# Attention block: wider step groups with eight probability buffers, the prompt output moved after the maxima, and small vector scratch folded into the reciprocal buffer

A Trainium2 kernel in raw Bass, reviewed for correctness before it was run.

## The reference

~~~python
import math
import jax
import jax.numpy as jnp
from jax import lax
import numpy as np
D_MODEL = 1024
BATCH = 1
SEQ = 256
DEPTH = 2
DEC_BATCH = 1
DEC_SEQ = 1024
PAST_LEN = 256
GRID_W = 64
HEAD_DIM = 64
A_HEADS = 8
A_KV_HEADS = 2
A_GROUP = A_HEADS // A_KV_HEADS
A_WIDTH = A_HEADS * HEAD_DIM
B_HEADS = 4
B_QK_DIM = 32
B_V_DIM = 64
B_WIDTH = B_HEADS * B_V_DIM
C_HEADS = 4
C_DK = 32
C_DV = 64
C_WIDTH = C_HEADS * C_DV
GATE_RANK = 16
GLA_TAU = 16.0
CHUNK = 64
D_MIX = A_WIDTH + B_WIDTH + C_WIDTH
Q_BLOCK = 128
ROPE_THETA = 10000.0
EPS = 1e-6
IN_SIZES = (A_WIDTH, A_KV_HEADS * HEAD_DIM, A_KV_HEADS * HEAD_DIM,
            B_HEADS * 2 * B_QK_DIM, B_HEADS * 2 * B_QK_DIM, B_WIDTH,
            C_HEADS * C_DK, C_HEADS * C_DK, C_WIDTH, 2 * GATE_RANK, D_MIX)
IN_WIDTH = sum(IN_SIZES)
kernel_name = 'hybrid_diffusion_parallel_heads_step'
def rms_norm(x, g):
    xf = x.astype(jnp.float32)
    y = xf * lax.rsqrt(jnp.mean(xf * xf, axis=-1, keepdims=True) + EPS)
    return (y * g.astype(jnp.float32)).astype(x.dtype)
def split_heads(t, n_heads):
    b, l, _ = t.shape
    return t.reshape(b, l, n_heads, -1).transpose(0, 2, 1, 3)
def merge_heads(t):
    b, n, l, d = t.shape
    return t.transpose(0, 2, 1, 3).reshape(b, l, n * d)
def rope_1d(x, pos):
    half = x.shape[-1] // 2
    freq = ROPE_THETA ** (-jnp.arange(half, dtype=jnp.float32) / half)
    ang = pos.astype(jnp.float32)[:, None] * freq[None, :]
    cos, sin = jnp.cos(ang), jnp.sin(ang)
    xf = x.astype(jnp.float32)
    x1, x2 = xf[..., :half], xf[..., half:]
    return jnp.concatenate([x1 * cos - x2 * sin, x2 * cos + x1 * sin], axis=-1)
def rope_2d(x, pos_row, pos_col):
    d = x.shape[-1] // 2
    return jnp.concatenate([rope_1d(x[..., :d], pos_row), rope_1d(x[..., d:], pos_col)], axis=-1).astype(x.dtype)
def sweep_query_blocks(attend, q):
    lead = q.shape[:-2]
    lq, d = q.shape[-2], q.shape[-1]
    nb = lq // Q_BLOCK
    qb = jnp.moveaxis(q.reshape(*lead, nb, Q_BLOCK, d), -3, 0)
    ob = lax.map(attend, qb)
    return jnp.moveaxis(ob, 0, -3).reshape(*lead, lq, ob.shape[-1])
def gqa_attention(q, k, v):
    scale = q.shape[-1] ** -0.5
    def attend(qb):
        s = jnp.einsum('bkgqd,bksd->bkgqs', qb, k).astype(jnp.float32) * scale
        p = jax.nn.softmax(s, axis=-1).astype(v.dtype)
        return jnp.einsum('bkgqs,bksd->bkgqd', p, v)
    return sweep_query_blocks(attend, q)
def diff_attention(q, k, v, lam):
    scale = B_QK_DIM ** -0.5
    k1, k2 = k[..., :B_QK_DIM], k[..., B_QK_DIM:]
    lam32 = lam.astype(jnp.float32)
    def attend(qb):
        s1 = jnp.einsum('bhqd,bhsd->bhqs', qb[..., :B_QK_DIM], k1).astype(jnp.float32) * scale
        s2 = jnp.einsum('bhqd,bhsd->bhqs', qb[..., B_QK_DIM:], k2).astype(jnp.float32) * scale
        a = jax.nn.softmax(s1, axis=-1) - lam32 * jax.nn.softmax(s2, axis=-1)
        return jnp.einsum('bhqs,bhsd->bhqd', a.astype(v.dtype), v)
    return sweep_query_blocks(attend, q)
def gla_scan(q, k, v, g, s0):
    b, h, l, _ = q.shape
    n = l // CHUNK
    def to_chunks(t):
        return jnp.moveaxis(t.reshape(b, h, n, CHUNK, t.shape[-1]), 2, 0)
    mask = jnp.tril(jnp.ones((CHUNK, CHUNK), dtype=bool))
    def step(s, inp):
        qc, kc, vc, gc = inp
        cum = jnp.cumsum(gc, axis=-2)
        q_t = qc * jnp.exp(cum)
        k_t = kc * jnp.exp(-cum)
        a = jnp.where(mask, jnp.einsum('bhid,bhjd->bhij', q_t, k_t), 0.0)
        o = jnp.einsum('bhid,bhde->bhie', q_t, s) + jnp.einsum('bhij,bhje->bhie', a, vc)
        last = cum[..., -1:, :]
        s_new = jnp.exp(last)[..., 0, :, None] * s + jnp.einsum('bhjd,bhje->bhde', kc * jnp.exp(last - cum), vc)
        return s_new, o
    s_fin, o = lax.scan(step, s0, (to_chunks(q), to_chunks(k), to_chunks(v), to_chunks(g)))
    o = jnp.moveaxis(o, 0, 2).reshape(b, h, l, v.shape[-1])
    return o, s_fin
def gla_bidirectional(q, k, v, g_f, g_b, s_f0, s_b0):
    o_f, s_f = gla_scan(q, k, v, g_f, s_f0)
    flip = lambda t: jnp.flip(t, axis=2)
    o_b, s_b = gla_scan(flip(q), flip(k), flip(v), flip(g_b), s_b0)
    return o_f + flip(o_b), s_f, s_b
def trunk_layer(x, mod, lp, lam, lam_init, pos, ctx):
    (g_pre, g_post, w_in, w_out, a_q_gain, a_k_gain, b_out_gain,
     c_w_f, c_b_f, c_w_b, c_b_b, c_out_gain) = lp
    bsz, l, _ = x.shape
    f32 = jnp.float32
    shift, scale, gate = jnp.split(mod, 3, axis=-1)
    h = rms_norm(x, g_pre) * (1.0 + scale[:, None, :]) + shift[:, None, :]
    z = h @ w_in
    (a_q, a_k, a_v, b_q, b_k, b_v, c_q, c_k, c_v, c_lr, u) = jnp.split(
        z, np.cumsum(IN_SIZES)[:-1].tolist(), axis=-1)
    a_q = rms_norm(split_heads(a_q, A_HEADS), a_q_gain)
    a_k = rms_norm(split_heads(a_k, A_KV_HEADS), a_k_gain)
    a_v = split_heads(a_v, A_KV_HEADS)
    b_q = split_heads(b_q, B_HEADS)
    b_k = split_heads(b_k, B_HEADS)
    b_v = split_heads(b_v, B_HEADS)
    c_q = split_heads(c_q, C_HEADS).astype(f32) * (C_DK ** -0.5)
    c_k = split_heads(c_k, C_HEADS).astype(f32)
    c_v = split_heads(c_v, C_HEADS).astype(f32)
    g_f = split_heads(jax.nn.log_sigmoid((c_lr[..., :GATE_RANK] @ c_w_f + c_b_f).astype(f32)) / GLA_TAU, C_HEADS)
    g_b = split_heads(jax.nn.log_sigmoid((c_lr[..., GATE_RANK:] @ c_w_b + c_b_b).astype(f32)) / GLA_TAU, C_HEADS)
    if ctx is None:
        a_k_all, a_v_all, b_k_all, b_v_all = a_k, a_v, b_k, b_v
        s_f0 = jnp.zeros((bsz, C_HEADS, C_DK, C_DV), f32)
        s_b0 = jnp.zeros((bsz, C_HEADS, C_DK, C_DV), f32)
    else:
        pos_row, pos_col = pos
        ck_a, cv_a, ck_b, cv_b, cs_f, cs_b = ctx
        a_q = rope_2d(a_q, pos_row, pos_col)
        a_k = rope_2d(a_k, pos_row, pos_col)
        b_q = jnp.concatenate([rope_2d(b_q[..., :B_QK_DIM], pos_row, pos_col),
                               rope_2d(b_q[..., B_QK_DIM:], pos_row, pos_col)], axis=-1)
        b_k = jnp.concatenate([rope_2d(b_k[..., :B_QK_DIM], pos_row, pos_col),
                               rope_2d(b_k[..., B_QK_DIM:], pos_row, pos_col)], axis=-1)
        a_k_all = jnp.concatenate([ck_a.astype(a_k.dtype), a_k], axis=2)
        a_v_all = jnp.concatenate([cv_a.astype(a_v.dtype), a_v], axis=2)
        b_k_all = jnp.concatenate([ck_b.astype(b_k.dtype), b_k], axis=2)
        b_v_all = jnp.concatenate([cv_b.astype(b_v.dtype), b_v], axis=2)
        s_f0 = cs_f.astype(f32)
        s_b0 = cs_b.astype(f32)
    o_a = gqa_attention(a_q.reshape(bsz, A_KV_HEADS, A_GROUP, l, HEAD_DIM), a_k_all, a_v_all)
    o_a = o_a.reshape(bsz, A_HEADS, l, HEAD_DIM)
    o_b = rms_norm(diff_attention(b_q, b_k_all, b_v_all, lam), b_out_gain) * (1.0 - lam_init)
    o_c, s_f, s_b = gla_bidirectional(c_q, c_k, c_v, g_f, g_b, s_f0, s_b0)
    o_c = rms_norm(o_c.astype(x.dtype), c_out_gain)
    mixed = jnp.concatenate([merge_heads(o_a), merge_heads(o_b), merge_heads(o_c)], axis=-1) * jax.nn.silu(u)
    y = mixed @ w_out
    x_new = x + gate[:, None, :] * rms_norm(y, g_post)
    if ctx is None:
        return x_new, (a_k, a_v, b_k, b_v, s_f.astype(x.dtype), s_b.astype(x.dtype))
    return x_new, None
def setup_inputs(seed: int = 0) -> dict:
    key = jax.random.key(seed)
    ks = jax.random.split(key, 28)
    f32 = jnp.float32
    def nrm(k, shape, s):
        return jax.random.normal(k, shape, f32) * s
    return {
        'x_prompt': nrm(ks[0], (BATCH, SEQ, D_MODEL), 1.0),
        'x_sample': nrm(ks[1], (DEC_BATCH, DEC_SEQ, D_MODEL), 1.0),
        'c': nrm(ks[2], (DEC_BATCH, D_MODEL), 1.0),
        'cache_a_k': nrm(ks[3], (DEC_BATCH, DEPTH, A_KV_HEADS, PAST_LEN, HEAD_DIM), 1.0),
        'cache_a_v': nrm(ks[4], (DEC_BATCH, DEPTH, A_KV_HEADS, PAST_LEN, HEAD_DIM), 1.0),
        'cache_b_k': nrm(ks[5], (DEC_BATCH, DEPTH, B_HEADS, PAST_LEN, 2 * B_QK_DIM), 1.0),
        'cache_b_v': nrm(ks[6], (DEC_BATCH, DEPTH, B_HEADS, PAST_LEN, B_V_DIM), 1.0),
        'state_c_fwd': nrm(ks[7], (DEC_BATCH, DEPTH, C_HEADS, C_DK, C_DV), 1.0),
        'state_c_bwd': nrm(ks[8], (DEC_BATCH, DEPTH, C_HEADS, C_DK, C_DV), 1.0),
        'c_ctx': nrm(ks[9], (D_MODEL,), 1.0),
        'w_mod': nrm(ks[10], (DEPTH, D_MODEL, 3 * D_MODEL), D_MODEL ** -0.5),
        'b_mod': nrm(ks[11], (DEPTH, 3 * D_MODEL), 0.02),
        'g_pre': 1.0 + nrm(ks[12], (DEPTH, D_MODEL), 0.02),
        'g_post': 1.0 + nrm(ks[13], (DEPTH, D_MODEL), 0.02),
        'w_in': nrm(ks[14], (DEPTH, D_MODEL, IN_WIDTH), D_MODEL ** -0.5),
        'w_out': nrm(ks[15], (DEPTH, D_MIX, D_MODEL), D_MIX ** -0.5),
        'a_q_gain': 1.0 + nrm(ks[16], (DEPTH, HEAD_DIM), 0.02),
        'a_k_gain': 1.0 + nrm(ks[17], (DEPTH, HEAD_DIM), 0.02),
        'b_lambda_q1': nrm(ks[18], (DEPTH, B_QK_DIM), 0.1),
        'b_lambda_k1': nrm(ks[19], (DEPTH, B_QK_DIM), 0.1),
        'b_lambda_q2': nrm(ks[20], (DEPTH, B_QK_DIM), 0.1),
        'b_lambda_k2': nrm(ks[21], (DEPTH, B_QK_DIM), 0.1),
        'b_out_gain': 1.0 + nrm(ks[22], (DEPTH, B_V_DIM), 0.02),
        'c_gate_w_fwd': nrm(ks[23], (DEPTH, GATE_RANK, C_HEADS * C_DK), GATE_RANK ** -0.5),
        'c_gate_b_fwd': nrm(ks[24], (DEPTH, C_HEADS * C_DK), 0.02),
        'c_gate_w_bwd': nrm(ks[25], (DEPTH, GATE_RANK, C_HEADS * C_DK), GATE_RANK ** -0.5),
        'c_gate_b_bwd': nrm(ks[26], (DEPTH, C_HEADS * C_DK), 0.02),
        'c_out_gain': 1.0 + nrm(ks[27], (DEPTH, C_DV), 0.02),
    }
def reference(x_prompt, x_sample, c, cache_a_k, cache_a_v, cache_b_k, cache_b_v, state_c_fwd, state_c_bwd,
              c_ctx, w_mod, b_mod, g_pre, g_post, w_in, w_out, a_q_gain, a_k_gain,
              b_lambda_q1, b_lambda_k1, b_lambda_q2, b_lambda_k2, b_out_gain,
              c_gate_w_fwd, c_gate_b_fwd, c_gate_w_bwd, c_gate_b_bwd, c_out_gain):
    rows = x_sample.shape[1] // GRID_W
    t = jnp.arange(rows * GRID_W)
    pos = (t // GRID_W, t % GRID_W)
    lam_base = (jnp.exp(jnp.sum(b_lambda_q1.astype(jnp.float32) * b_lambda_k1.astype(jnp.float32), axis=-1))
                - jnp.exp(jnp.sum(b_lambda_q2.astype(jnp.float32) * b_lambda_k2.astype(jnp.float32), axis=-1)))
    y_p, y_s = x_prompt, x_sample
    ctx_layers = []
    for l in range(DEPTH):
        lam_init = 0.8 - 0.6 * math.exp(-0.3 * l)
        lam = lam_base[l] + lam_init
        lp = (g_pre[l], g_post[l], w_in[l], w_out[l], a_q_gain[l], a_k_gain[l], b_out_gain[l],
              c_gate_w_fwd[l], c_gate_b_fwd[l], c_gate_w_bwd[l], c_gate_b_bwd[l], c_out_gain[l])
        mod_ctx = (jax.nn.silu(c_ctx) @ w_mod[l] + b_mod[l])[None, :]
        mod_lat = jax.nn.silu(c) @ w_mod[l] + b_mod[l]
        y_p, ctx_l = trunk_layer(y_p, mod_ctx, lp, lam, lam_init, None, None)
        ctx_cache = (cache_a_k[:, l], cache_a_v[:, l], cache_b_k[:, l], cache_b_v[:, l],
                     state_c_fwd[:, l], state_c_bwd[:, l])
        y_s, _ = trunk_layer(y_s, mod_lat, lp, lam, lam_init, pos, ctx_cache)
        ctx_layers.append(ctx_l)
    new_a_k, new_a_v, new_b_k, new_b_v, new_state_c_fwd, new_state_c_bwd = [
        jnp.stack(ts, axis=1) for ts in zip(*ctx_layers)]
    return (y_p, y_s, new_a_k, new_a_v, new_b_k, new_b_v, new_state_c_fwd, new_state_c_bwd)
_drawn_inputs = setup_inputs
def setup_inputs(seed=0):
    import zlib
    import numpy as np
    out = dict(_drawn_inputs(seed))
    spreads = {}
    factors = {'cache_a_k': 3.579,
     'cache_a_v': 3.151,
     'state_c_fwd': 8.0,
     'state_c_bwd': 8.0,
     'g_post': 3.526,
     'a_q_gain': 8.0,
     'a_k_gain': 2.898,
     'b_lambda_q2': 3.294,
     'b_lambda_k2': 7.119,
     'b_out_gain': 6.753,
     'c_gate_b_fwd': 4.521,
     'c_gate_b_bwd': 5.058,
     'c_out_gain': 6.157}
    for name, (base, spread) in spreads.items():
        noise = np.random.default_rng([zlib.crc32(name.encode()), seed]).standard_normal(out[name].shape)
        drawn = base * np.exp(spread * noise) if base else spread * noise
        out[name] = jnp.asarray(drawn.astype(out[name].dtype))
    for name, factor in factors.items():
        out[name] = (out[name] * factor).astype(out[name].dtype)
    return out
~~~

## The kernel before

This version passed the check below.

Parts that the change does not touch are left out, as marked.

~~~python
from contextlib import ExitStack
import concourse.bass as bass
from concourse import mybir
F32 = mybir.dt.float32
F32R = mybir.dt.float32r
ACT = mybir.ActivationFunctionType
ALU = mybir.AluOpType
AX_X = mybir.AxisListType.X
P = 128
D_MODEL = 1024
DEPTH = 2
SEQ, DEC_SEQ, PAST = 256, 1024, 256
GRID_W = 64
HEAD_DIM = 64
A_HEADS, A_KV = 8, 2
B_HEADS, B_QK, B_V = 4, 32, 64
C_HEADS, C_DK, C_DV = 4, 32, 64
RANK, TAU = 16, 16.0
EPS = 1e-6
ROPE_THETA = 10000.0
KD = D_MODEL // P
TS = DEC_SEQ // P
TP = SEQ // P
T = TS + TP
TOK = T * P
NB = 512
Z_COLS = 3 * NB
# ... lines 28 to 30 left out
IN_WIDTH = U_COL0 + D_MODEL
BLOCKS = [("z", 2 * NB, NB), ("z", 0, NB), ("z", NB, NB), ("c", C_COL0, NB),
          ("u", U_COL0, NB), ("u", U_COL0 + NB, NB), ("lr", LR_COL0, P)]
Z_BLOCKS = 3
RING = 12
STAGES = 4
def tile_rows(t):
    return slice(t * P, (t + 1) * P)
class Chain:
    def __init__(self, eng, sem):
        self.eng, self.sem, self.n = eng, sem, 0
    def __call__(self, ins):
        self.n += 1
        ins.then_inc(self.sem, 1)
        self.eng.wait_ge(self.sem, self.n)
class ProjectionFront:
    def __init__(self, nc, ctx, l, io, per, s):
        self.l, self.io, self.per, self.s = l, io, per, s
        self.stage = ctx.enter_context(nc.sbuf_tensor("w_stage", [P, STAGES, NB], F32))
        self.xs = ctx.enter_context(nc.sbuf_tensor("x_tiles", [P, 2, D_MODEL], F32))
        self.xn = ctx.enter_context(nc.sbuf_tensor("x_normed", [P, D_MODEL], F32))
        self.ss = ctx.enter_context(nc.sbuf_tensor("x_stats", [P, 3, T], F32))
        self.tp = [ctx.enter_context(nc.psum_tensor(f"h_tr{i}", [P, KD, P], F32)) for i in range(2)]
# ... lines 54 to 95 left out
def modulation_block(nc, l, io, per, f, s):
    NT = 3 * KD
    PARTS = 3
    HEAD = 2 * D_MODEL
    with ExitStack() as ctx:
        def sb(name, shape, dt=F32):
            return ctx.enter_context(nc.sbuf_tensor(name, shape, dt))
# ... lines 103 to 112 left out
        acc = [ctx.enter_context(nc.psum_tensor(f"mod_acc{i}", [P, NB], F32)) for i in range(PARTS)]
        tr = ctx.enter_context(nc.psum_tensor("mod_tr", [P, NB], F32))
# ... lines 115 to 166 left out
        def _(act):
            C = C_HEADS * C_DK
# ... lines 169 to 193 left out
        def _(dve):
# ... lines 195 to 206 left out
            do(dve.tensor_tensor(prod[:, :, :], lams[:, 0:4:2, :], lams[:, 1:4:2, :], ALU.mult))
            dve.tensor_reduce(dots[:, :], prod[:, :, :], AX_X, ALU.add).then_inc(s["m_dot"], 2)
            dve.wait_ge(s["m_exp"], 1)
            do(dve.tensor_tensor(per["neg_lam"][:, :], dots[:, 1:2], dots[:, 0:1], ALU.subtract))
# ... lines 211 to 223 left out
def projection_block(nc, l, io, per, f, s):
    with ExitStack() as ctx:
        def sb(name, shape, dt=F32):
            return ctx.enter_context(nc.sbuf_tensor(name, shape, dt))
# ... lines 228 to 237 left out
        zp = [ctx.enter_context(nc.psum_tensor(f"z_acc{i}", [P, NB], F32)) for i in range(4)]
        block = ctx.enter_context(nc.Block())
        Zs, Us = io["Zs"], io["Us"]
        NW = KD * len(BLOCKS)
# ... lines 242 to 255 left out
        U_BLOCK = [kind for kind, _, _ in BLOCKS].index("u")
# ... lines 257 to 417 left out
        def _(dve):
            do = Chain(dve, s["p_dve"])
            def affine(t):
# ... lines 421 to 424 left out
                for k in range(KD):
                    ins = dve.tensor_scalar(h32[:, k, :], tp[t % 2][:, k, :], per["h_scale"][:, g, k:k + 1],
                                            per["h_shift"][:, g, k:k + 1], ALU.mult, ALU.add)
                ins.then_inc(s["p_h32"], 1)
            def lo_h(t):
                dve.wait_ge(s["p_hhi"], t + 1)
# ... lines 431 to 448 left out
            def head_sums(i):
# ... lines 450 to 454 left out
                w = heads * HEAD_DIM
                dve.tensor_reduce(hst[:, i % 2, 0, 0:heads], heads_view(tm[:, 0, 0:w], heads), AX_X,
                                  ALU.add).then_inc(s["p_hss"], 1)
            def finish_tile(i):
                b, t = divmod(i, T)
# ... lines 460 to 499 left out
            for i, (b, what, j) in enumerate(uses):
                if b == 0 and j + 2 < T:
                    affine(j + 2)
                    lo_h(j + 2)
# ... lines 504 to 509 left out
CHUNK = 64
NC_S, NC_P = DEC_SEQ // CHUNK, SEQ // CHUNK
S_SLOTS = NC_S + 1 + NC_P + 1
def gla_block(nc, l, io, per, mid, att, s):
    CD, CV = C_HEADS * C_DK, C_HEADS * C_DV
    with ExitStack() as ctx:
        def sb(name, shape, dt=F32):
            return ctx.enter_context(nc.sbuf_tensor(name, shape, dt))
        def ps(name):
            return ctx.enter_context(nc.psum_tensor(name, [P, NB], F32))
# ... lines 520 to 527 left out
        kt = sb("k_scaled", [P, 2, 2, 2, P])
        qbd = sb("q_blockdiag", [P, 2, 2, C_HEADS, P])
        am = sb("a_masked", [P, 2, 2, C_HEADS, P])
        k2t = sb("k_by_token", [P, 2, 2, P])
        post = sb("post_by_row", [2 * KD, P])
# ... lines 533 to 536 left out
        block = ctx.enter_context(nc.Block())
        oc = mid["oc"]
        def slot0(t):
            return 0 if t < TS else NC_S + 1
# ... lines 541 to 546 left out
        def _(sp):
# ... lines 548 to 550 left out
            for d, name in enumerate(("state_c_fwd", "state_c_bwd")):
                for h in range(C_HEADS):
                    sp.dma_start(st[h * C_DK:(h + 1) * C_DK, d, 0, h * C_DV:(h + 1) * C_DV],
                                 io[name][bass.ds(l, 1), h, :, :].rearrange("a x y -> (a x) y")).then_inc(s["g_st0"], 16)
            sp.wait_ge(s["g_post"], 1)
# ... lines 556 to 559 left out
            for d, name in enumerate(("new_state_c_fwd", "new_state_c_bwd")):
                for h in range(C_HEADS):
                    sp.dma_start(io[name][bass.ds(l, 1), h, :, :].rearrange("a x y -> (a x) y"),
                                 st[h * C_DK:(h + 1) * C_DK, d, S_SLOTS - 1, h * C_DV:(h + 1) * C_DV]).then_inc(s["g_new"], 16)
            sp.wait_ge(s["g_new"], 16 * 2 * C_HEADS)
        @block.tensor
        def _(pe):
# ... lines 567 to 586 left out
            for t in range(T):
# ... lines 588 to 615 left out
                if t:
                    pe.wait_ge(s["g_oi"], t)
                for h in range(C_HEADS):
                    cols = slice(h * C_DV, (h + 1) * C_DV)
                    for d in range(2):
                        mm = pe.matmul(o_ps[:, cols], am[:, b, d, h, :], per["cv"][:, t, cols], start=(d == 0), stop=(d == 1))
# ... lines 622 to 634 left out
        def _(pool):
            def blockdiag(t):
# ... lines 637 to 640 left out
                for d in range(2):
                    ins = pool.tensor_tensor(qbd[:, b, d, :, :], qt[:, t, d, :].unsqueeze(1).broadcast_to([P, C_HEADS, P]),
                                             per["bdmask"][:, :].unsqueeze(2).broadcast_to([P, C_HEADS, P]), ALU.mult)
                ins.then_inc(s["g_qbd"], 1)
            pool.wait_ge(s["a_ones"], 4)
            split(pool, s, per, att, "A", 0, 0)
# ... lines 647 to 650 left out
        def _(act):
# ... lines 652 to 663 left out
            def exps(t):
# ... lines 665 to 674 left out
                for d in range(2):
                    for c in range(2):
                        cols = slice(c * CHUNK, (c + 1) * CHUNK)
                        ins = act.activation(ex[:, b, 2, d, cols], cum[:, d, cols], ACT.Exp, scale=-1.0 / TAU,
                                             bias=lc[:, b, d, c:c + 1])
                ins.then_inc(s["g_exp"], 1)
            exps(0)
            for t in range(T):
# ... lines 683 to 692 left out
        def _(dve):
# ... lines 694 to 721 left out
            def advance(d, t, c):
                n = slot0(t) + step_of(d, t, c)
                do(dve.scalar_tensor_tensor(out=st[:, d, n + 1, :], in0=st[:, d, n, :], scalar=el[:, t, d, c:c + 1],
                                            in1=st[:, d, n + 1, :], op0=ALU.mult, op1=ALU.add))
            scale_qk(0)
            for t in range(T):
                b = t % 2
                for d in range(2):
                    dve.wait_ge(s["g_at"], 2 * t + d + 1)
                    if t >= 2:
                        dve.wait_ge(s["g_o"], t - 1)
                    dve.tensor_tensor(am[:, b, d, :, :], at_ps[d][:, :].rearrange("p (h i) -> p h i", h=C_HEADS),
                                      per["tri"][:, d, :].unsqueeze(1).broadcast_to([P, C_HEADS, P]),
                                      ALU.mult).then_inc(s["g_am"], 1)
                if t + 1 < T:
                    scale_qk(t + 1)
                dve.wait_ge(s["g_ds"], t + 1)
                for c in range(2):
                    for d in range(2):
                        dst = st[:, d, slot0(t) + step_of(d, t, c) + 1, :].rearrange("p (h e) -> p h e", h=C_HEADS)
                        ins = dve.tensor_tensor(dst, ds_ps[c][:, d * CV:(d + 1) * CV].rearrange("p (h e) -> p h e", h=C_HEADS),
                                                per["bdmask"][:, :].unsqueeze(2).broadcast_to([P, C_HEADS, C_DV]), ALU.mult)
                ins.then_inc(s["g_dsm"], 1)
                dve.wait_ge(s["g_dsm"], t + 1)
                if t == 0:
                    dve.wait_ge(s["g_st0"], 16 * 2 * C_HEADS)
                for c in range(2):
                    advance(0, t, c)
            def join(n):
                t = backward[n]
                dve.wait_ge(s["g_inter"], n + 1)
                dve.tensor_tensor(oc[:, t, :], cum_ps[n % 2][:, 0:CV], oi[:, t, :], ALU.add).then_inc(s["g_oc"], 1)
            dve.wait_ge(s["g_oi"], T)
            for n, t in enumerate(backward):
                advance(1, t, 1)
                advance(1, t, 0)
                dve.sem_inc(s["g_bwd"], 1)
                if n == TP - 1:
                    dve.sem_inc(s["g_chain"], 1)
                if n >= 2:
                    join(n - 2)
            join(T - 2)
            join(T - 1)
KT = (PAST + DEC_SEQ + SEQ) // P
KT_S = (PAST + DEC_SEQ) // P
KEYS = KT * P
STEPS = KT_S + 1
PROMPT_AT = 5
TILE_AT = (0, 1, 2, 3, 4, None, 5, 6, 7, 8, 9)
GROUPS = ((0, 1), (2, 3), (4, 5), (6, 7), (8, 9))
LAST = 10
UNITS = 2 * A_HEADS
PREP = 30
PREP_Q, PREP_MAX, PREP_LAST = 3, 6, 27
NPB = 6
DIRECT = 1
SCORE_BANKS, WORK_BANKS = 3, 4
CHUNKS = 2 * KT_S + 1
PROMPT_USE = 20
SLOTS = (((0, 2), (2, 2), (4, 2)), ((6, 2), (8, 3), (11, 2)), ((13, 2), (15, 3), (18, 2)), ((20, 2), (22, 3), (25, 2)))
QK_W = {"A": HEAD_DIM, "B": B_QK}
SPLIT_CHAIN = {"A": 4, "B": 5}
def attention_front(nc, ctx):
    def sb(name, shape, dt=F32):
        return ctx.enter_context(nc.sbuf_tensor(name, shape, dt))
    return {
        "kraw": {u: sb(f"k_raw{u}", [P, KT, QK_W[u]]) for u in "AB"},
        "qraw": {u: sb(f"q_raw{u}", [P, T, QK_W[u]]) for u in "AB"},
        "v": {u: sb(f"v{u}", [P, KT, HEAD_DIM]) for u in "AB"},
        "kst": {u: sb(f"k_stack{u}", [P, KT, P], F32R) for u in "AB"},
        "qst": {u: sb(f"q_stack{u}", [P, T, P], F32R) for u in "AB"},
        "qst2": sb("q_stackA2", [P, T, P], F32R)}
def fresh(u, h):
    return u == "B" or h % (A_HEADS // A_KV) == 0
def raw_loads(u, h):
    return sum(48 if fresh(u, x) else 16 for x in range(h + 1))
def v_loads(u, h):
    return sum(32 for x in range(h + 1) if fresh(u, x))
def load_part(sp, s, l, io, u, dst, h, what, sem):
    w = HEAD_DIM if what == "v" else QK_W[u]
    if u == "A":
        kv = h // (A_HEADS // A_KV)
        c = {"q": h * HEAD_DIM, "k": A_HEADS * HEAD_DIM + kv * HEAD_DIM,
             "v": (A_HEADS + A_KV) * HEAD_DIM + kv * HEAD_DIM}[what]
    else:
        base, nb = (A_HEADS + 2 * A_KV) * HEAD_DIM, B_HEADS * 2 * B_QK
        c = {"q": base + h * B_QK, "k": base + nb + h * B_QK, "v": base + 2 * nb + (h // 2) * B_V}[what]
# ... lines 809 to 811 left out
    if what != "q":
        cache = io[f"cache_{u.lower()}_{what}"]
        head = h // (A_HEADS // A_KV) if u == "A" else h // 2
        c0 = (h % 2) * B_QK if (u == "B" and what == "k") else 0
        src = cache[bass.ds(l, 1), bass.ds(head, 1), :, bass.ds(c0, w)].rearrange("a b (t p) d -> p (a b t) d", p=P)
        sp.dma_start(dst[:, 0:first, 0:w], src).then_inc(s[sem], 16)
# ... lines 818 to 824 left out
def split(pool, s, per, att, u, h, chain0):
    n = [0]
    def do(ins):
        n[0] += 1
        ins.then_inc(s["a_pool"], 1)
        pool.wait_ge(s["a_pool"], chain0 + n[0])
    def copy(dst, src):
# ... lines 832 to 838 left out
    if u == "A":
        do(pool.tensor_tensor(ks[:, :, w:2 * w], k, ks[:, :, 0:w].bitcast(F32), ALU.subtract))
        do(copy(qs[:, :, w:2 * w], qs[:, :, 0:w].bitcast(F32)))
        ins = pool.tensor_tensor(att["qst2"][:, :, 0:w], q, qs[:, :, 0:w].bitcast(F32), ALU.subtract)
    else:
        do(pool.tensor_tensor(ks[:, :, 2 * w:3 * w], k, ks[:, :, 0:w].bitcast(F32), ALU.subtract))
        do(copy(ks[:, :, w:2 * w], ks[:, :, 0:w].bitcast(F32)))
        do(copy(qs[:, :, 2 * w:3 * w], qs[:, :, 0:w].bitcast(F32)))
        ins = pool.tensor_tensor(qs[:, :, w:2 * w], q, qs[:, :, 0:w].bitcast(F32), ALU.subtract)
    ins.then_inc(s[f"a_split{u}"], 1)
def split_lo(pool, s, att, u, h):
    w = QK_W[u]
    k, q, ks, qs = att["kraw"][u][:, :, :], att["qraw"][u][:, :, :], att["kst"][u], att["qst"][u]
    pool.wait_ge(s[f"a_hi{u}"], h)
    k_lo = ks[:, :, w:2 * w] if u == "A" else ks[:, :, 2 * w:3 * w]
    q_lo = att["qst2"][:, :, 0:w] if u == "A" else qs[:, :, w:2 * w]
    if fresh(u, h):
        pool.tensor_tensor(k_lo, k, ks[:, :, 0:w].bitcast(F32), ALU.subtract)
    pool.tensor_tensor(q_lo, q, qs[:, :, 0:w].bitcast(F32), ALU.subtract).then_inc(s[f"a_split{u}"], 1)
def attention_block(nc, l, io, per, mid, att, s):
    A, B = "A", "B"
    SCALE = {A: float(HEAD_DIM) ** -0.5, B: float(B_QK) ** -0.5}
    with ExitStack() as ctx:
        def sb(name, shape, dt=F32):
            return ctx.enter_context(nc.sbuf_tensor(name, shape, dt))
        v, kst, qst, qst2 = att["v"], att["kst"], att["qst"], att["qst2"]
        kT = {u: sb(f"kT{u}", [P, KEYS], F32R) for u in (A, B)}
        kT2 = sb("kTA2", [P, KEYS], F32R)
        qT = {u: sb(f"qT{u}", [P, TOK], F32R) for u in (A, B)}
        qT2 = {u: sb(f"qT2{u}", [P, TOK], F32R) for u in (A, B)}
        pr = sb("probs", [P, NPB, DEC_SEQ])
        acc = sb("prob_sums", [P, 2, DEC_SEQ])
        nmx = sb("neg_max_parts", [P, T, 3])
        rs = sb("recip_sums", [P, NB])
        rsp = sb("recip_prompt", [P, P])
        csq = sb("c_squares", [P, 2, C_HEADS * C_DV])
        stats = sb("c_stats", [P, 3, T, C_HEADS])
        sc = [ctx.enter_context(nc.psum_tensor(f"scores{i}", [P, NB], F32)) for i in range(SCORE_BANKS)]
        ob = ctx.enter_context(nc.psum_tensor("att_out", [P, NB], F32))
        wk = [ctx.enter_context(nc.psum_tensor(f"work{i}", [P, NB], F32)) for i in range(WORK_BANKS)]
        block = ctx.enter_context(nc.Block())
        m_cols = {A: qst2[:, :, HEAD_DIM], B: qst[B][:, :, 3 * B_QK]}
        def of_unit(p):
            return "AB"[p % 2], p // 2
        def summed(p):
            return KT_S - DIRECT
        def adds(p, i):
            before = sum(summed(x) - 1 for x in range(p))
            j = len([t for t in TILE_AT[:i + 1] if t is not None and t < summed(p)])
            return before + max(j - 1, 1)
        def chunk(p, i, c=0):
            return p * CHUNKS + 2 * i + c - (1 if i > PROMPT_AT else 0)
        def exps_done(p, i):
            return chunk(p, i, 0 if i == PROMPT_AT else 1) + 1
        def wanted(p, i):
            u, h = of_unit(p)
            return i >= PREP_Q or fresh(u, h)
        uses = [("prep", 0, i) for i in range(PREP) if wanted(0, i)]
        for p in range(UNITS):
            nxt = [("prep", p + 1, i) for i in range(PREP) if wanted(p + 1, i)] if p + 1 < UNITS else []
            at = len([x for x in nxt if x[2] < PROMPT_USE])
            uses += nxt[:at] + [("prompt", p, 0)] + nxt[at:] + [("sums", p, 0)]
        place = {x: n for n, x in enumerate(uses)}
        by_act = {n for n, (kind, p, i) in enumerate(uses) if kind == "prep" and (i < PREP_Q or i >= PREP_LAST)}
        act_count, work_count = [0], [0]
        for n, x in enumerate(uses):
# ... lines 905 to 939 left out
        def _(pool):
            for p in range(UNITS):
                u, h = of_unit(p)
                for j in range(1, summed(p)):
# ... lines 944 to 947 left out
                    if j == 1:
                        if p >= 2:
                            pool.wait_ge(s["a_sum"], p - 1)
                        ins = pool.tensor_tensor(a, pr[:, (n - 1) % NPB, :], pr[:, n % NPB, :], ALU.add)
                    else:
                        pool.wait_ge(s["a_add"], adds(p, i) - 1)
                        ins = pool.tensor_tensor(a, a, pr[:, n % NPB, :], ALU.add)
                    ins.then_inc(s["a_add"], 1)
                    if j == 6 and p + 2 < UNITS:
                        split_lo(pool, s, att, u, h + 1)
        @block.tensor
        def _(pe):
            def prep(p, i):
# ... lines 961 to 974 left out
                elif i < PREP_MAX or i >= PREP_LAST:
                    g = i - (PREP_Q if i < PREP_MAX else PREP_LAST)
                    src = qst2 if u == A and i >= PREP_LAST else qst[u]
                    for t in range(4 * g, min(4 * g + 4, T)):
                        mm = pe.matmul(bank[:, (t - 4 * g) * P:(t - 4 * g + 1) * P], src[:, t, :], per["ident_r"][:, :],
# ... lines 980 to 992 left out
            def scores(p, i, c):
                u, h = of_unit(p)
                m = chunk(p, i, c)
                if m >= SCORE_BANKS:
                    pe.wait_ge(s["a_exp"], m - SCORE_BANKS + 1)
                if i == 0 and c == 0:
                    wait_read(pe, prep_use(p, PREP - 1))
                bank = sc[m % SCORE_BANKS]
# ... lines 1001 to 1012 left out
            def weigh(p, i):
                u, h = of_unit(p)
                n = p * STEPS + i
                probs = pr[:, n % NPB, :]
                pe.wait_ge(s["a_exp"], exps_done(p, i))
                if i == 0:
# ... lines 1019 to 1034 left out
            def sums(p):
                bank = work_bank(pe, sums_use(p))
                for j in range(summed(p), KT_S):
                    last = pr[:, (p * STEPS + TILE_AT.index(j)) % NPB, :]
                    for rows, q in halves(NB):
                        pe.matmul(bank[rows, :], per["ones"][:, :], last[:, q], start=(j == summed(p)), stop=False)
# ... lines 1041 to 1052 left out
            def run_unit(p):
                nxt = p + 1
                for g in range(len(GROUPS) - 1):
                    for piece, step in zip(SLOTS[g], GROUPS[g + 1]):
                        pieces(nxt, *piece)
                        ahead(p, step)
                    pieces(nxt, *SLOTS[g][-1])
                    for i in GROUPS[g]:
                        weigh(p, i)
                ahead(p, LAST)
                for i in GROUPS[-1]:
                    weigh(p, i)
                pieces(nxt, PREP_LAST, PREP - PREP_LAST)
                weigh(p, LAST)
                sums(p)
                if nxt < UNITS:
                    for i in GROUPS[0]:
                        ahead(nxt, i)
            for i in range(PREP):
                prep(0, i)
            for i in GROUPS[0]:
                ahead(0, i)
            for p in range(UNITS):
                run_unit(p)
        @block.scalar
        def _(act):
            def stand(p, i):
# ... lines 1080 to 1082 left out
                if i < PREP_Q:
                    cols = slice(i * NB, (i + 1) * NB)
                    ins = act.copy(kT[u][:, cols], bank[:, :])
                    if u == A:
                        ins = act.copy(kT2[0:HEAD_DIM, cols], bank[0:HEAD_DIM, :])
                else:
                    g = i - PREP_LAST
                    cols = slice(g * NB, min((g + 1) * NB, TOK))
                    ins = act.copy(qT2[u][:, cols], bank[:, 0:cols.stop - cols.start])
                ins.then_inc(s["a_wkact"], 1)
            def exps(p, i):
                u, h = of_unit(p)
                n = p * STEPS + i
                if n >= NPB:
                    po, before = divmod(n - NPB, STEPS)
                    act.wait_ge(s["a_pv"], n - NPB + 1)
                    act.wait_ge(s["a_add"], adds(po, before))
                    j = TILE_AT[before]
                    if j is not None and j >= summed(po):
                        act.wait_ge(s["a_sum"], po + 1)
                for c in range(1 if i == PROMPT_AT else 2):
                    m = chunk(p, i, c)
                    act.wait_ge(s["a_scores"], m + 1)
                    act.activation(pr[:, n % NPB, c * NB:(c + 1) * NB], sc[m % SCORE_BANKS][:, :], ACT.Exp,
                                   scale=SCALE[u]).then_inc(s["a_exp"], 1)
            def split_hi(u, h):
# ... lines 1109 to 1120 left out
            def run_unit(p):
                u, h = of_unit(p)
                nxt = p + 1 if p + 1 < UNITS else None
                for i in range(STEPS):
# ... lines 1125 to 1127 left out
                            for x in range(2 * i - 2, min(2 * i, PREP_Q)):
                                if wanted(nxt, x):
                                    stand(nxt, x)
                        if i == LAST:
                            for x in range(PREP_LAST, PREP):
                                stand(nxt, x)
                    elif i == PROMPT_AT:
                        act.wait_ge(s["g_css"], 1)
                        act.activation(stats[:, 1, :, :], stats[:, 0, :, :], ACT.Sqrt, bias=per["eps"][:, :],
                                       scale=1.0 / C_DV).then_inc(s["g_cstd"], 1)
                    if i == PROMPT_AT and p + 2 < UNITS:
                        split_hi(u, h + 1)
            for i in range(PREP):
                if i < PREP_Q or i >= PREP_LAST:
                    stand(0, i)
            for p in range(UNITS):
                run_unit(p)
        @block.vector
        def _(dve):
            def maxima(p):
                u, h = of_unit(p)
                for i in range(PREP_Q, PREP_MAX):
                    cols = slice((i - PREP_Q) * NB, min((i - PREP_Q + 1) * NB, TOK))
                    dve.wait_ge(s["a_work"], worked(p, i))
                    dve.tensor_copy(qT[u][:, cols], wk[prep_use(p, i) % WORK_BANKS][:, 0:cols.stop - cols.start]
                                    ).then_inc(s["a_wkdve"], 1)
                for i in range(PREP_MAX, PREP_LAST):
                    if p and i == PROMPT_USE:
                        prompt_output(p - 1)
                    m = i - PREP_MAX
                    bank = wk[prep_use(p, i) % WORK_BANKS]
                    dve.wait_ge(s["a_work"], worked(p, i))
                    if m < 2 * TS:
                        dst, src = nmx[:, m // 2, m % 2:m % 2 + 1], bank[:, :]
                    else:
                        q0 = 2 * (m - 2 * TS)
                        dst = nmx[:, q0:q0 + 2, 2] if q0 < TS else m_cols[u][:, TS:T]
                        src = bank[:, :].rearrange("p (t n) -> p t n", t=2)
                    dve.tensor_reduce(dst, src, AX_X, ALU.max, negate=True).then_inc(s["a_wkdve"], 1)
                wait_read(dve, prep_use(p, PREP_LAST - 1))
                dve.tensor_reduce(m_cols[u][:, 0:TS], nmx[:, 0:TS, :], AX_X, ALU.min).then_inc(s["a_nm"], 1)
            def weighted(p, o, r, first, n):
                u, h = of_unit(p)
                for c, (rows, _) in enumerate(halves(n)):
                    cols = slice(first + c * n, first + (c + 1) * n)
                    if u == A:
                        d0 = (h % 2) * HEAD_DIM
                        ins = dve.tensor_tensor(mid["oa"][d0:d0 + HEAD_DIM, h // 2, cols], o[rows, 0:n], r[rows, 0:n], ALU.mult)
                    else:
                        bh, half = divmod(h, 2)
                        d0 = (bh % 2) * HEAD_DIM
                        dst = mid["ob"][d0:d0 + HEAD_DIM, half, bh // 2, cols]
                        if half:
                            ins = dve.scalar_tensor_tensor(out=dst, in0=o[rows, 0:n], scalar=per["neg_lam"][rows, 0:1],
                                                           in1=r[rows, 0:n], op0=ALU.mult, op1=ALU.mult)
                        else:
                            ins = dve.tensor_tensor(dst, o[rows, 0:n], r[rows, 0:n], ALU.mult)
                return ins
            def prompt_output(p):
                bank = wk[prompt_use(p) % WORK_BANKS]
                dve.wait_ge(s["a_pv"], p * STEPS + PROMPT_AT + 1)
                dve.reciprocal(rsp[:, :], bank[:, P:2 * P]).then_inc(s["a_rs"], 1)
                dve.wait_ge(s["a_rs"], p + 1)
                weighted(p, bank, rsp, DEC_SEQ, P).then_inc(s["a_wkdve"], 1)
            def output(p):
                dve.wait_ge(s["a_sum"], p + 1)
                dve.reciprocal(rs[:, :], wk[sums_use(p) % WORK_BANKS][:, :]).then_inc(s["a_wkdve"], 1)
                wait_read(dve, sums_use(p))
                weighted(p, ob, rs, 0, NB).then_inc(s["a_out"], 1)
            def gla_norm():
                do = Chain(dve, s["g_norm"])
                oc = mid["oc"]
                for t in range(0, T, 2):
                    do(dve.tensor_tensor(csq[:, :, :], oc[:, t:t + 2, :], oc[:, t:t + 2, :], ALU.mult))
                    ins = dve.tensor_reduce(stats[:, 0, t:t + 2, :], csq[:, :, :].rearrange("p t (h e) -> p t h e", h=C_HEADS), AX_X,
                                            ALU.add)
                    if t + 2 < T:
                        do(ins)
                ins.then_inc(s["g_css"], 1)
                dve.wait_ge(s["g_cstd"], 1)
                do(dve.reciprocal(stats[:, 2, :, :], stats[:, 1, :, :]))
                o4 = oc[:, :, :].rearrange("p t (h e) -> p (t h) e", h=C_HEADS)
                r3 = stats[:, 2, :, :].rearrange("p t h -> p (t h)").unsqueeze(2).broadcast_to([P, T * C_HEADS, C_DV])
                do(dve.tensor_tensor(o4, o4, r3, ALU.mult))
                do(dve.tensor_tensor(o4, o4, per["gains"][:, 3, :].unsqueeze(1).broadcast_to([P, T * C_HEADS, C_DV]), ALU.mult))
            dve.memset(kT2[HEAD_DIM:, :].bitcast(F32), 0.0).then_inc(s["a_out"], 1)
            dve.wait_ge(s["a_out"], 1)
            dve.memset(kT2[HEAD_DIM:HEAD_DIM + 2, :].bitcast(F32), 1.0)
            maxima(0)
            for p in range(UNITS - 1):
                maxima(p + 1)
                output(p)
            gla_norm()
            prompt_output(UNITS - 1)
            output(UNITS - 1)
def output_front(per):
    su = per["cv"][:, :, :].rearrange("p t c -> p (t c)")[:, 0:2 * D_MODEL].rearrange("p (b k t) -> p b k t", b=2, k=KD)
    return su, [per["cqT"], per["ckT"]]
def load_su(sp, s, io, su, t):
    sp.dma_start(su[:, t % 2, :, :], io["Us"][:, tile_rows(t)].rearrange("(k p) t -> p k t", p=P)).then_inc(s[f"o_su{t % 2}"], 16)
def load_wo(sp, s, l, io, wst, k):
    sp.dma_start(wst[k % 4][:, 0:D_MODEL], io["w_out"][bass.ds(l, 1), k * P:(k + 1) * P, :].rearrange("a p n -> (a p) n")
                 ).then_inc(s[f"o_w{k % 4}"], 16)
def output_block(nc, l, io, per, mid, s):
    KA, KB, KC = 4, 2, 2
    with ExitStack() as ctx:
        def sb(name, shape, dt=F32):
            return ctx.enter_context(nc.sbuf_tensor(name, shape, dt))
# ... lines 1236 to 1249 left out
        tp = [ctx.enter_context(nc.psum_tensor(f"c_tr{i}", [P, KC, P], F32)) for i in range(2)]
        bs = [ctx.enter_context(nc.psum_tensor(f"b_sums{i}", [P, KB, P], F32)) for i in range(2)]
        yp = [ctx.enter_context(nc.psum_tensor(f"y_acc{i}", [P, D_MODEL], F32)) for i in range(2)]
# ... lines 1253 to 1255 left out
        BY_VECTOR = (2, 5)
# ... lines 1257 to 1303 left out
        def _(pe):
            def turn(t):
                if t >= 2:
                    pe.wait_ge(s["o_mix"], t - 1)
                for k in range(KC):
                    mm = pe.transpose(tp[t % 2][:, k, :], mid["oc"][:, t, k * P:(k + 1) * P], per["ident"][:, :])
                mm.then_inc(s["o_turned"], 1)
                pe.wait_ge(s["o_bsq"], t + 1)
# ... lines 1312 to 1318 left out
            for t in range(T):
# ... lines 1320 to 1322 left out
                for c in range(2):
                    cols = slice(c * NB, (c + 1) * NB)
                    for k in range(KD):
                        if t == 0 and c == 0:
                            wait_lo(pe, k)
                        for q, (mm_, ww) in enumerate(((m_hi, w_hi), (m_hi, w_lo), (m_lo, w_hi))):
                            mm = pe.matmul(yp[t % 2][:, cols], mm_[:, t % 2, k, :], ww[:, k, cols],
                                           start=(k == 0 and q == 0), stop=(k == KD - 1 and q == 2))
                mm.then_inc(s["o_acc"], 1)
                if t + 3 < T:
# ... lines 1333 to 1379 left out
        def _(dve):
            do = Chain(dve, s["o_dve"])
            def b_diff(t):
                o = mid["ob"]
                if t:
                    dve.wait_ge(s["o_bss"], t)
                do(dve.tensor_tensor(bd[:, t % 2, :, :], o[:, 0, :, tile_rows(t)], o[:, 1, :, tile_rows(t)], ALU.add))
                dve.tensor_tensor(bsq[:, :, :], bd[:, t % 2, :, :], bd[:, t % 2, :, :], ALU.mult).then_inc(s["o_bsq"], 1)
            def mix(t):
# ... lines 1389 to 1405 left out
            def finish(t):
# ... lines 1407 to 1413 left out
                dve.wait_ge(s[f"o_x{b}"], 16 * (t // 2 + 1))
                dve.tensor_tensor(yt[:, b, :], yt[:, b, :], xt[:, b, :], ALU.add).then_inc(s["o_y"], 1)
            b_diff(0)
            b_diff(1)
# ... lines 1418 to 1431 left out
def prologue_block(nc, io, per, s):
    with ExitStack() as ctx:
        crow = ctx.enter_context(nc.sbuf_tensor("cond_rows", [2 * KD, P], F32))
        tr = ctx.enter_context(nc.psum_tensor("cond_tr", [P, NB], F32))
# ... lines 1436 to 1448 left out
        def _(dve):
# ... lines 1450 to 1458 left out
            dve.tensor_tensor(per["sel"][:, :].rearrange("p (c g) -> p c g", c=2), eye[:, :, 0, 0:2], eye[:, :, 1, 0:2],
                              ALU.add).then_inc(s["c_set"], 1)
            dve.wait_ge(s["c_set"], 8)
            for r in range(2):
# ... lines 1463 to 1474 left out
SEMS = (["c_load", "c_set", "c_tr", "c_silu"]
# ... lines 1476 to 1485 left out
def program(nc, io):
    with ExitStack() as ctx:
        def sb(name, shape, dt=F32):
            return ctx.enter_context(nc.sbuf_tensor(name, shape, dt))
        s = {n: ctx.enter_context(nc.semaphore(n)) for n in SEMS}
        per = {
            "ident": sb("ident", [P, P]), "ident_r": sb("ident_r", [P, P], F32R), "tri": sb("tri", [P, 2, P]), "bdmask": sb("bdmask", [P, C_HEADS]),
            "cosA": sb("cosA", [P, TS, HEAD_DIM]), "sinA": sb("sinA", [P, TS, HEAD_DIM]),
            "cosB": sb("cosB", [P, TS, B_QK]), "sinB": sb("sinB", [P, TS, B_QK]),
# ... lines 1495 to 1497 left out
            "h_scale": sb("h_scale", [P, 2, KD]), "h_shift": sb("h_shift", [P, 2, KD]), "post": sb("post", [P, 2, KD]),
            "gate_w": sb("gate_w", [2 * RANK + 1, 2 * C_HEADS * C_DK]), "lrT": sb("lrT", [2 * RANK + 1, TOK]),
            "cqT": sb("cqT", [P, TOK]), "ckT": sb("ckT", [P, TOK]), "cv": sb("cv", [P, T, C_HEADS * C_DV]),
        }
        io["Zs"] = nc.dram_tensor("z_scratch", [TOK, Z_COLS], F32).ap()
        io["Us"] = nc.dram_tensor("u_scratch", [D_MODEL, TOK], F32).ap()
        io["Gs"] = nc.dram_tensor("post_scratch", [2, D_MODEL], F32).ap()
        prologue_block(nc, io, per, s)
        with nc.Fori(0, DEPTH) as l:
# ... lines 1507 to 1510 left out
            with ExitStack() as branch:
                mid = {n: branch.enter_context(nc.sbuf_tensor(n, shape, F32)) for n, shape in (
                    ("oa", [P, A_HEADS * HEAD_DIM // P, TOK]), ("ob", [P, 2, B_HEADS * B_V // P, TOK]), ("oc", [P, T, C_HEADS * C_DV]))}
                with ExitStack() as front:
                    att = attention_front(nc, front)
# ... lines 1516 to 1519 left out
_OUTS = {"y_prompt": (1, SEQ, D_MODEL), "y_sample": (1, DEC_SEQ, D_MODEL),
         "new_a_k": (1, DEPTH, A_KV, SEQ, HEAD_DIM), "new_a_v": (1, DEPTH, A_KV, SEQ, HEAD_DIM),
         "new_b_k": (1, DEPTH, B_HEADS, SEQ, 2 * B_QK), "new_b_v": (1, DEPTH, B_HEADS, SEQ, B_V),
         "new_state_c_fwd": (1, DEPTH, C_HEADS, C_DK, C_DV), "new_state_c_bwd": (1, DEPTH, C_HEADS, C_DK, C_DV)}
def shape_constants():
    import numpy as np
# ... lines 1526 to 1543 left out
def kernel(**inputs):
# ... lines 1545 to 1549 left out
    for name, a in {**inputs, **shape_constants()}.items():
        a = np.ascontiguousarray(a)
        arrays[f"in_{name}"] = a
        io[name] = nc.dram_tensor(f"in_{name}", a.shape, mybir.dt.from_np(a.dtype), kind="ExternalInput").ap()
    for name, shape in _OUTS.items():
        io[name] = nc.dram_tensor(f"out_{name}", shape, F32, kind="ExternalOutput").ap()
# ... lines 1556 to 1564 left out
~~~

## The change

The tensor engine sweeps each unit's eleven key steps in four groups instead of five, so more score and prep work sits between a step's exponentials and the matmuls that consume them. Two more `probs` buffers give that lookahead room. To pay for the space, the prompt reciprocals, the GLA squares and the GLA statistics become views of `rs`. The prompt's work bank now falls after prep piece 26, and the vector engine reads it after the unit's last maximum.

~~~diff
--- before.py
+++ after.py
@@ -767,19 +767,19 @@
 KEYS = KT * P
 STEPS = KT_S + 1
 PROMPT_AT = 5
 TILE_AT = (0, 1, 2, 3, 4, None, 5, 6, 7, 8, 9)
-GROUPS = ((0, 1), (2, 3), (4, 5), (6, 7), (8, 9))
+GROUPS = ((0, 1), (2, 3, 4), (5, 6, 7), (8, 9))
 LAST = 10
 UNITS = 2 * A_HEADS
 PREP = 30
 PREP_Q, PREP_MAX, PREP_LAST = 3, 6, 27
-NPB = 6
+NPB = 8
 DIRECT = 1
 SCORE_BANKS, WORK_BANKS = 3, 4
 CHUNKS = 2 * KT_S + 1
-PROMPT_USE = 20
-SLOTS = (((0, 2), (2, 2), (4, 2)), ((6, 2), (8, 3), (11, 2)), ((13, 2), (15, 3), (18, 2)), ((20, 2), (22, 3), (25, 2)))
+PROMPT_USE = 27
+SLOTS = (((0, 2), (2, 2), (4, 2), (6, 2)), ((8, 2), (10, 2), (12, 2), (14, 3)), ((17, 3), (20, 3), (23, 4)))
 QK_W = {"A": HEAD_DIM, "B": B_QK}
 SPLIT_CHAIN = {"A": 4, "B": 5}
 def attention_front(nc, ctx):
     def sb(name, shape, dt=F32):
@@ -869,11 +869,10 @@
         pr = sb("probs", [P, NPB, DEC_SEQ])
         acc = sb("prob_sums", [P, 2, DEC_SEQ])
         nmx = sb("neg_max_parts", [P, T, 3])
         rs = sb("recip_sums", [P, NB])
-        rsp = sb("recip_prompt", [P, P])
-        csq = sb("c_squares", [P, 2, C_HEADS * C_DV])
-        stats = sb("c_stats", [P, 3, T, C_HEADS])
+        rsp, csq = rs[:, 0:P], rs[:, 0:C_HEADS * C_DV]
+        stats = rs[:, 3 * P:3 * P + 3 * T * C_HEADS].rearrange("p (a t h) -> p a t h", a=3, t=T)
         sc = [ctx.enter_context(nc.psum_tensor(f"scores{i}", [P, NB], F32)) for i in range(SCORE_BANKS)]
         ob = ctx.enter_context(nc.psum_tensor("att_out", [P, NB], F32))
         wk = [ctx.enter_context(nc.psum_tensor(f"work{i}", [P, NB], F32)) for i in range(WORK_BANKS)]
         block = ctx.enter_context(nc.Block())
@@ -1151,10 +1150,8 @@
                     dve.wait_ge(s["a_work"], worked(p, i))
                     dve.tensor_copy(qT[u][:, cols], wk[prep_use(p, i) % WORK_BANKS][:, 0:cols.stop - cols.start]
                                     ).then_inc(s["a_wkdve"], 1)
                 for i in range(PREP_MAX, PREP_LAST):
-                    if p and i == PROMPT_USE:
-                        prompt_output(p - 1)
                     m = i - PREP_MAX
                     bank = wk[prep_use(p, i) % WORK_BANKS]
                     dve.wait_ge(s["a_work"], worked(p, i))
                     if m < 2 * TS:
@@ -1165,8 +1162,10 @@
                         src = bank[:, :].rearrange("p (t n) -> p t n", t=2)
                     dve.tensor_reduce(dst, src, AX_X, ALU.max, negate=True).then_inc(s["a_wkdve"], 1)
                 wait_read(dve, prep_use(p, PREP_LAST - 1))
                 dve.tensor_reduce(m_cols[u][:, 0:TS], nmx[:, 0:TS, :], AX_X, ALU.min).then_inc(s["a_nm"], 1)
+                if p:
+                    prompt_output(p - 1)
             def weighted(p, o, r, first, n):
                 u, h = of_unit(p)
                 for c, (rows, _) in enumerate(halves(n)):
                     cols = slice(first + c * n, first + (c + 1) * n)
@@ -1196,13 +1195,12 @@
                 weighted(p, ob, rs, 0, NB).then_inc(s["a_out"], 1)
             def gla_norm():
                 do = Chain(dve, s["g_norm"])
                 oc = mid["oc"]
-                for t in range(0, T, 2):
-                    do(dve.tensor_tensor(csq[:, :, :], oc[:, t:t + 2, :], oc[:, t:t + 2, :], ALU.mult))
-                    ins = dve.tensor_reduce(stats[:, 0, t:t + 2, :], csq[:, :, :].rearrange("p t (h e) -> p t h e", h=C_HEADS), AX_X,
-                                            ALU.add)
-                    if t + 2 < T:
+                for t in range(T):
+                    do(dve.tensor_tensor(csq, oc[:, t, :], oc[:, t, :], ALU.mult))
+                    ins = dve.tensor_reduce(stats[:, 0, t, :], csq.rearrange("p (h e) -> p h e", h=C_HEADS), AX_X, ALU.add)
+                    if t + 1 < T:
                         do(ins)
                 ins.then_inc(s["g_css"], 1)
                 dve.wait_ge(s["g_cstd"], 1)
                 do(dve.reciprocal(stats[:, 2, :, :], stats[:, 1, :, :]))
~~~

## The check

The check is the build for the chip, then a run in the instruction-level simulator with its race detector on. The run must end, and the outputs must be finite and agree with the reference within bounds. The ways it can end:

A. it passes
B. a data race: two accesses to the same memory (SBUF, PSUM or DRAM) that nothing orders, a PSUM bank conflict among them
C. a semaphore race: a wait that different increments can meet, or an increment or clear that is not ordered with a wait and can change what the wait sees
D. deadlock or hang: instructions wait on each other for ever, whether the build finds the cycle, the simulator stops, or the run times out
E. NaN or inf turns up in an output or on the way
F. wrong values: finite, but they differ from the reference by more than the check allows
G. a read of memory that was never written or still holds another tile's data, or an access out of bounds
H. the build refuses the kernel: no space, an operand or instruction that the hardware rules do not allow, or a check of the builder such as low-precision accumulation
I. the chip stops the program with an error

## The review, before the run

**Schedule coverage.** `zip(SLOTS[g], GROUPS[g + 1])` pairs 4 slots with 3 steps, 4 with 3, and 3 with 2. `SLOTS[g][-1]` is always the extra slot. The pieces run 0–7, 8–16 and 17–26, then 27–29 by `pieces(nxt, PREP_LAST, ...)`. Steps 2–4, 5–7, 8–9 and 10 are each scored once and weighed in order.

**Work banks.** `uses` places the prompt after pieces below 27. The tensor engine reaches `weigh(p, 5)` after pieces 23–26 and before 27, so the orders agree. The vector engine reads 3–26, then the prompt, then the sums, which is the order of `a_wkdve`. With four banks the prompt waits for piece 23 to be read, 27–29 wait for 24–26, and `sums(p)` waits for the prompt's read. `prompt_output(p)` needs only `a_pv` of step 5, so there is no cycle.

**Probability ring.** `exps` at step n waits for `a_pv` n−7 and for the pool add of the old tile.
- Scoring step 7 needs the exponentials of steps 5 and 6, which need weighs of the previous unit.
- Scoring step 9 needs the exponentials of step 8, hence weigh 0, already issued.
- Scoring step 10 needs the exponentials of step 9, hence weigh 1.
- The direct tile at step 10 is overwritten at step 7 of the next unit, behind `act.wait_ge(s["a_sum"], po + 1)`. `sums` precedes that unit's scores.

**ACT.** `stand(nxt, 2)` follows `exps(p, 2)`, whose scores precede piece 6. Pieces 27–29 follow `ahead(p, LAST)`. No deadlock found.

**Aliasing, generic unit.** `rsp` is columns 0–127 of `rs`, `csq` is 0–255 and `stats` is 384–503 of 512, so `csq` and `stats` are disjoint.
- `prompt_output(p)` overwrites `rs` after `output(p-1)` read it. The `wait_read` on piece 26 stands between them.
- `output(p)` overwrites `rsp` after `wait_ge(a_sum, p + 1)`. For p < 15 that wait includes the prompt read, because `sums(p)` takes the same bank.

**Aliasing, tail: the place that deserves the least trust.**
- After `output(14)`, `gla_norm` writes `csq` with no wait after `weighted` read `rs`.
- For unit 15 no pieces stand between prompt and sums, so `a_sum` 16 does not cover `prompt_output(15)`. `output(15)` then overwrites `rsp` behind its reader by program order alone.

Both pairs are write-after-read on one in-order queue, and the reads start first. The Trainium skill's "VectorE: DVE Perf Modes" measures stale data for same-engine read-after-write, and every such pair here keeps its wait (`a_rs`, `wait_read`, `do`). A detector that demands completion even for write-after-read on one engine would object here. The existing wait between the two `kT2` memsets and the `do(ins)` on `csq` keep that possibility open.

**Statistics.** ACT reads and writes `stats` between `g_css` and `g_cstd`, while the vector engine waits. The last `csq` read precedes `g_css`, so `prompt_output(15)` may reuse those columns. The final multiplies are chained before `output(15)` overwrites `stats`.

**Space.** `pr` grows by 8192 bytes per partition, and 512 + 2048 + 480 = 3040 come back. Visible persistent tensors are 35,024 bytes, `mid` 51,200, the attention front 42,240 and this block 82,040, together 210,504. The Trainium skill's "SBUF — State Buffer" gives about 208 KiB usable, 212,992 bytes. That leaves about 2.4 KiB for the left-out `per` entries (ones, gains, eps and a few small ones), which look like about 2 KiB. It is tight, but likely fits.

**Shapes and numerics.** The views are access patterns sliced again, as `su` already is. The reduction of `csq` to [P, 4] per tile gives the same sums as the two-tile form. No arithmetic changes, and the unused half of a prompt slot has no visible reader.

Chances: A 60%, B 25%, C 1%, D 3%, E 1%, F 3%, G 1%, H 5%, I 1%.

Forecast: A

## The result

The version failed with a data race.

~~~text
RaceCondition: Single-core race (core 0)
WRITE(recip_sums) without proper synchronization with prior op READ(recip_sums) which is DVE instruction #1012, but this WRITE is only synchronized with DVE instructions through #1011.
Prior Instruction I-10996 : DVE TensorTensor wait:S[a_wkdve]>=414 out=[dt.float32@oa_set+331520:[[5120, 64], [1, 512]]] in=[dt.float32@att_out_set:[[512, 64], [1, 512]], dt.float32@recip_sums_set:[[512, 64], [1, 512]]] op=AluOpType.mult 
Current Instruction I-10998 : DVE TensorTensor out=[dt.float32@recip_sums_set:[[512, 128], [1, 256]]] in=[dt.float32@oc_set:[[2560, 128], [1, 256]], dt.float32@oc_set:[[2560, 128], [1, 256]]] op=AluOpType.mult  update:S[g_norm]++1
~~~

## The repair

A later version passed the same check. Against the failing version:

~~~diff
--- before.py
+++ after.py
@@ -1179,28 +1179,31 @@
                         if half:
                             ins = dve.scalar_tensor_tensor(out=dst, in0=o[rows, 0:n], scalar=per["neg_lam"][rows, 0:1],
                                                            in1=r[rows, 0:n], op0=ALU.mult, op1=ALU.mult)
                         else:
                             ins = dve.tensor_tensor(dst, o[rows, 0:n], r[rows, 0:n], ALU.mult)
                 return ins
             def prompt_output(p):
                 bank = wk[prompt_use(p) % WORK_BANKS]
                 dve.wait_ge(s["a_pv"], p * STEPS + PROMPT_AT + 1)
+                dve.wait_ge(s["a_out"], p + 1)
                 dve.reciprocal(rsp[:, :], bank[:, P:2 * P]).then_inc(s["a_rs"], 1)
                 dve.wait_ge(s["a_rs"], p + 1)
                 weighted(p, bank, rsp, DEC_SEQ, P).then_inc(s["a_wkdve"], 1)
             def output(p):
                 dve.wait_ge(s["a_sum"], p + 1)
+                wait_read(dve, prompt_use(p))
                 dve.reciprocal(rs[:, :], wk[sums_use(p) % WORK_BANKS][:, :]).then_inc(s["a_wkdve"], 1)
                 wait_read(dve, sums_use(p))
                 weighted(p, ob, rs, 0, NB).then_inc(s["a_out"], 1)
             def gla_norm():
                 do = Chain(dve, s["g_norm"])
+                dve.wait_ge(s["a_out"], UNITS)
                 oc = mid["oc"]
                 for t in range(T):
                     do(dve.tensor_tensor(csq, oc[:, t, :], oc[:, t, :], ALU.mult))
                     ins = dve.tensor_reduce(stats[:, 0, t, :], csq.rearrange("p (h e) -> p h e", h=C_HEADS), AX_X, ALU.add)
                     if t + 1 < T:
                         do(ins)
                 ins.then_inc(s["g_css"], 1)
                 dve.wait_ge(s["g_cstd"], 1)
                 do(dve.reciprocal(stats[:, 2, :, :], stats[:, 1, :, :]))
~~~

## Which parts matter

Each of these was run through the same check:

- only the part of the repair at lines 1188 to 1188 (from `dve.reciprocal(rsp[:, :], bank[:, P:2 * P]).then_inc(s["a_rs"], 1)`) of the failing version: failed with a data race, as before
- only the part of the repair at lines 1193 to 1193 (from `dve.reciprocal(rs[:, :], wk[sums_use(p) % WORK_BANKS][:, :]).then_inc(`) of the failing version: failed with a data race, as before
- only the part of the repair at lines 1198 to 1198 (from `oc = mid["oc"]`) of the failing version: failed with a data race, as before
- the repair without its part at lines 1188 to 1188 (from `dve.reciprocal(rsp[:, :], bank[:, P:2 * P]).then_inc(s["a_rs"], 1)`) of the failing version: passed the check
- the repair without its part at lines 1193 to 1193 (from `dve.reciprocal(rs[:, :], wk[sums_use(p) % WORK_BANKS][:, :]).then_inc(`) of the failing version: failed with a data race, as before
- the repair without its part at lines 1198 to 1198 (from `oc = mid["oc"]`) of the failing version: failed with a data race, as before

## Why

**The fault.** The change makes three separate buffers views of one: `rsp, csq = rs[:, 0:P], rs[:, 0:C_HEADS * C_DV]`, and `stats` behind them. Accesses that were independent became write-after-read pairs on `recip_sums`, and two of them at the tail have no wait between them.

**The reported pair.** The prior instruction writes `oa_set+331520`. A row of `oa` is 4 × 1280 = 5120 elements, and 331520 = 64 × 5120 + 3840. That is partition 64, column 3 × 1280, so head 7 of A, which is unit 14. It is the first half of `weighted(p, ob, rs, 0, NB)` in `output(14)`.

Its wait agrees with that. By then the vector engine has made 16 × 24 prep reads, 15 prompt reads and 15 sums reads: 384 + 30 = 414, the `a_wkdve` value printed. The wait therefore completes the reciprocal that wrote `rs` (#1011). It does not complete the multiplies that read `rs`, of which the first is #1012.

The code then leaves the loop and enters `gla_norm()`. Its first instruction is `do(dve.tensor_tensor(csq, oc[:, t, :], oc[:, t, :], ALU.mult))`. `Chain` waits after its instruction, not before, so this first write carries no wait, as the printed instruction shows. It writes columns 0–255 of all 128 partitions while the engine is known complete only through #1011. Before the change `csq` was its own tensor, and this order did not matter.

**The second pair.** For units below 15, prep pieces 27–29 of the next unit lie between a prompt use and its sums use. The sums then take the same one of four banks, and `a_sum` follows the prompt's read. Unit 15 has no next unit, so its sums take the bank right after the prompt's. The wait for `a_sum` 16 then does not cover the multiply in `prompt_output(15)`. `output(15)` overwrites `rs` after it with no wait for that read to complete.

**The repair.** Two waits do the work.
- `dve.wait_ge(s["a_out"], UNITS)` in `gla_norm`. `a_out` counts one memset and outputs 0–14, which is 16, exactly `UNITS`. The write now follows the last read of `output(14)`.
- `wait_read(dve, prompt_use(p))` in `output`. It orders the new reciprocal after the prompt's multiply, which increments `a_wkdve`.

Each alone still failed with a data race. Leaving out either one also failed, so both are needed.

The wait `dve.wait_ge(s["a_out"], p + 1)` in `prompt_output` is not needed: the repair without it passed. By the code, `wait_read(dve, prep_use(p, PREP_LAST - 1))` already covers the earlier output in the loop, and the `do` chain in `gla_norm` covers it for unit 15.

The two waits are real orderings on completion, not a way around the detector.

**Not settled.** The messages of the partial runs are not printed. That the remaining race without the wait in `output` is the one at unit 15 comes from reading the code.

## On a chip

Nothing shown says this pair would give wrong data on a chip: both instructions are on the vector engine, whose queue is in order, and the hazard the Trainium skill measures in "VectorE: DVE Perf Modes" is read-after-write, not write-after-read. No page measures a write overtaking an earlier instruction's read there, and that page says the drain is no data-visibility fence, so harm is neither shown nor excluded.

## The review in hindsight

The review named both unordered pairs, with the right units, called them the place of least trust, and even described the detector that would object. It still forecast A and gave B 25%.

What went wrong is the weight put on "Both pairs are write-after-read on one in-order queue, and the reads start first." That argues about the chip's timing, while the check includes a race detector. The forecast leaned, without evidence, on a detector that accepts program order for a write-after-read on one engine.

The code before the change held evidence against that. In the old `gla_norm`, `do(ins)` waits for the `tensor_reduce` that reads `csq` before the next multiply overwrites `csq`. The next multiply uses nothing the reduce produced, so the pair that this wait orders with the next multiply is a write-after-read. The wait on `a_out` between the two overlapping `kT2` memsets orders a write after a write, so it serves no read-after-write either. The review cited both and treated them as a mere possibility; they were printed signs of the rule in force.

The rest of the trace, covering banks, ring, schedule and the loop's generic units, is not contradicted by the printed runs. Of the places it marked safe, `prompt_output` after the earlier output, which the repair also guards, proved not to need its wait; the new wait in `output` was not tested apart for units below 15.

## What to carry to other kernels

When scratch buffers are folded into one, list every new write-after-read and write-after-write pair, same-engine pairs included, and name the wait that covers the earlier access. A wait on the instruction that produced a buffer does not cover the instructions that consume it; this detector asks for completion of the reader even between two compute instructions on the vector engine's one in-order queue. Check the last trip and the code after the loop separately, because waits and bank reuse that order the generic trip may vanish there.
